# A change to a kernel

A Trainium2 kernel in Tile. Each change is traced through the code before it is run; then its result is given, and at the end why.

## The inputs

From the reference program:

~~~python
D_MODEL = 1024
BATCH = 1
SEQ = 512
DEPTH = 1
CHUNK = 64
ROPE_THETA = 10000.0
RMS_EPS = 1e-6
NEG_INF = -1e30
A_HEADS = 8
A_HEAD_DIM = 64
A_WIDTH = A_HEADS * A_HEAD_DIM
IDX_HEADS = 8
IDX_DIM = 64
IDX_ROPE_DIM = 32
TOPK_MAX = 256
SPARSE_Q_BLOCK = 32
B_HEADS = 8
B_NOPE_DIM = 64
B_ROPE_DIM = 32
B_QK_DIM = B_NOPE_DIM + B_ROPE_DIM
B_V_DIM = 64
B_WIDTH = B_HEADS * B_V_DIM
Q_LORA = 384
KV_LORA = 256
DENSE_Q_BLOCK = 128
D_MIX = A_WIDTH + B_WIDTH
IN_SPLITS = (A_WIDTH, A_WIDTH, A_WIDTH, A_WIDTH, IDX_HEADS * IDX_DIM, IDX_DIM, IDX_HEADS,
             Q_LORA, KV_LORA, B_ROPE_DIM, B_WIDTH)
D_IN = 4 * A_WIDTH + IDX_HEADS * IDX_DIM + IDX_DIM + IDX_HEADS + Q_LORA + KV_LORA + B_ROPE_DIM + B_WIDTH
kernel_name = "hybrid_dsa_mla_parallel_heads"
_drawn_inputs = setup_inputs
def setup_inputs(seed: int = 0) -> dict:
    key = jax.random.key(seed)
    ks = jax.random.split(key, 12)
    f32 = jnp.float32
    def gain(k, n):
        return 1.0 + 0.02 * jax.random.normal(k, (DEPTH, n), f32)
    x = jax.random.normal(ks[0], (BATCH, SEQ, D_MODEL), f32)
    norm_gain = gain(ks[1], D_MODEL)
    w_in = jax.random.normal(ks[2], (DEPTH, D_MODEL, D_IN), f32) * D_MODEL ** -0.5
    a_q_norm = gain(ks[3], A_HEAD_DIM)
    a_k_norm = gain(ks[4], A_HEAD_DIM)
    b_q_latent_norm = gain(ks[5], Q_LORA)
    b_kv_latent_norm = gain(ks[6], KV_LORA)
    w_uq = jax.random.normal(ks[7], (DEPTH, Q_LORA, B_HEADS * B_QK_DIM), f32) * Q_LORA ** -0.5
    w_ukv = jax.random.normal(ks[8], (DEPTH, KV_LORA, B_HEADS * (B_NOPE_DIM + B_V_DIM)), f32) * KV_LORA ** -0.5
    b_q_norm = gain(ks[9], B_QK_DIM)
    b_k_norm = gain(ks[10], B_QK_DIM)
    w_out = jax.random.normal(ks[11], (DEPTH, D_MIX, D_MODEL), f32) * D_MIX ** -0.5
    return {"x": x, "norm_gain": norm_gain, "w_in": w_in, "a_q_norm": a_q_norm,
            "a_k_norm": a_k_norm, "b_q_latent_norm": b_q_latent_norm,
            "b_kv_latent_norm": b_kv_latent_norm, "w_uq": w_uq, "w_ukv": w_ukv,
            "b_q_norm": b_q_norm, "b_k_norm": b_k_norm, "w_out": w_out}
def setup_inputs(seed=0):
    import zlib
    import numpy as np
    out = dict(_drawn_inputs(seed))
    spreads = {}
    factors = {'norm_gain': 6.317,
     'a_q_norm': 8.0,
     'a_k_norm': 8.0,
     'b_q_latent_norm': 8.0,
     'b_kv_latent_norm': 8.0,
     'b_q_norm': 8.0,
     'b_k_norm': 8.0}
    for name, (base, spread) in spreads.items():
        noise = np.random.default_rng([zlib.crc32(name.encode()), seed]).standard_normal(out[name].shape)
        drawn = base * np.exp(spread * noise) if base else spread * noise
        out[name] = __import__('jax').numpy.asarray(drawn.astype(out[name].dtype))
    for name, factor in factors.items():
        out[name] = (out[name] * factor).astype(out[name].dtype)
    return out
~~~

## The kernel

This version passes the check below.

~~~python
from contextlib import ExitStack
import numpy as np
import concourse.bass as bass
import concourse.tile as tile
from concourse import mybir
from concourse._compat import with_exitstack
F32 = mybir.dt.float32
F32R = mybir.dt.float32r
AF = mybir.ActivationFunctionType
OP = mybir.AluOpType
AX = mybir.AxisListType
S = 512
D = 1024
NT = S // 128
EPS = 1e-6
NEG = -1e30
TOPK = 128
COL = {"q_a": 0, "k_a": 512, "v_a": 1024, "g_a": 1536, "q_i": 2048, "k_i": 2560,
       "c_q": 2632, "c_kv": 3016, "k_rope": 3272, "g_b": 3304}
def constants():
    pos = np.arange(S, dtype=np.float32)
    def table(d):
        half = d // 2
        freqs = np.power(10000.0, -np.arange(half) * 2.0 / d).astype(np.float32)
        ang = (pos[:, None] * freqs[None, :]).astype(np.float64)
        c, s = np.cos(ang), np.sin(ang)
        t = np.stack([np.concatenate([c, c], 1), np.concatenate([-s, s], 1)], 1)
        return t.reshape(NT, 128, 2, d).transpose(1, 2, 0, 3).reshape(128, -1).astype(np.float32)
    q = np.arange(128)
    mask = np.where((q[None, :] // 64) <= (q[:, None] // 64), 0.0, NEG).astype(np.float32)
    wide = np.concatenate([np.zeros((128, 384), np.float32), mask], 1)
    return np.ascontiguousarray(
        np.concatenate([table(64), table(32), np.eye(128, dtype=np.float32), wide], 1))
@with_exitstack
def layer(ctx: ExitStack, tc: tile.TileContext, x, norm_gain, w_in, a_q_norm, a_k_norm, b_q_latent,
          b_kv_latent, w_uq, w_ukv, b_q_norm, b_k_norm, w_out, cst, out):
    nc = tc.nc
    P = ctx.enter_context(tc.tile_pool(name="sb", bufs=1))
    PS = ctx.enter_context(tc.tile_pool(name="ps", bufs=1, space=bass.MemoryType.PSUM))
    ctx.enter_context(tc.manual_schedule(engines={mybir.EngineType.PE}))
    BUFS = {"tmp": 5, "sml": 24, "b8": 4, "qk8": 4, "V": 2, "gm": 11, "bk": 4, "bq": 4, "pt2": 4, "pt1": 4, "wst": 3, "wh": 9,
            "wl": 9, "z0": 2, "z1": 2, "z2": 2, "z3": 2, "m8": 4}
    def sb(tag, shape, dt=F32, name=None):
        return P.tile(list(shape), dt, name=name or tag, tag=tag, bufs=BUFS[tag])
    def tmp(shape=(128, 512)):
        return sb("tmp", shape)
    def small(n):
        return sb("sml", (128, n))
    BANKS = {"mm": 3, "tr": 2, "sc": 2, "pv": 1}
    def psum(tag):
        return PS.tile([128, 512], F32, name=tag, tag=tag, bufs=BANKS[tag])
    def f32(ap):
        return ap.bitcast(F32)
    def rows(ap, n):
        return bass.AP(tensor=ap.tensor, offset=ap.offset, ap=[[0, 128], [1, n]])
    def tok(t):
        return slice(t * 128, t * 128 + 128)
    clock = [0.0]
    waiting = []
    def matmul(o, l, r, start, stop):
        nc.tensor.matmul(o, l, r, start=start, stop=stop)
        clock[0] += max(r.shape[-1], 128) * 0.417
    def transpose(o, i, idn):
        nc.tensor.transpose(o, i, idn)
        clock[0] += 107.0
    def later(ns, fn):
        waiting.append((clock[0] + ns, len(waiting), fn))
    def tick():
        while True:
            due = [w for w in waiting if w[0] <= clock[0]]
            if not due:
                return
            w = min(due, key=lambda e: e[:2])
            waiting.remove(w)
            w[2]()
    def settle():
        while waiting:
            w = min(waiting, key=lambda e: e[:2])
            waiting.remove(w)
            w[2]()
    def run(g):
        for _ in g:
            tick()
    def take(g, n):
        for _ in range(n):
            if next(g, None) is None:
                return
            yield 1
    def weave(*streams):
        live = [[g, n, 0] for g, n in streams]
        while live:
            s = min(live, key=lambda e: e[2] / e[1])
            if next(s[0], None) is None:
                live.remove(s)
            s[2] += 1
            tick()
    def low(g, offset):
        while True:
            with tc.high_priority(offset=-offset):
                if next(g, None) is None:
                    return
            yield 1
    def mm3(o, lh, ll, rh, rl, first, last):
        matmul(o, lh, rh, first, False)
        matmul(o, lh, rl, False, False)
        matmul(o, ll, rh, False, last)
    def mm2(o, l, rh, rl, first, last):
        matmul(o, l, rh, first, False)
        matmul(o, l, rl, False, last)
    xv = x.rearrange("(t p) d -> p t d", p=128)
    xin = [sb("qk8", (128, 2, D), name=f"xin{i}") for i in range(2)]
    ident = P.tile([128, 128], F32, name="ident")
    grow = tmp((16, 128))
    for t in range(NT):
        nc.sync.dma_start(xin[t // 2][:, t % 2], xv[:, t])
        if t == 1:
            nc.sync.dma_start(ident, cst[:, 768:896])
            nc.sync.dma_start(grow[0:8], norm_gain.rearrange("(k p) -> k p", p=128))
            nc.sync.dma_start(grow[8:11], b_q_latent.rearrange("(k p) -> k p", p=128))
            nc.sync.dma_start(grow[11:13], b_kv_latent.rearrange("(k p) -> k p", p=128))
    nhalf = P.tile([128, 8], F32, name="nhalf")
    nc.gpsimd.memset(nhalf, -0.5)
    ones = P.tile([128, 1], F32, name="ones")
    nc.gpsimd.memset(ones, 1.0)
    def rsqrt(dst, src):
        nc.gpsimd.tensor_tensor(dst, src, nhalf[:, :src.shape[-1]], op=OP.pow)
    AHEAD = 9
    A0 = 1
    X3 = 4
    X4 = 2
    IB = ("sc",)
    KT = (5, 3, 5, 6)
    I0, I1, I2 = 10, 6, 18
    SK = (1, 0, 0, 0, 1, 0)
    copies, used = [], [0]
    def first(ins, m=3):
        for c in copies[used[0] + 1 + m:]:
            tc.add_manual_dep(c.ins, ins.ins.name, mybir.DependencyInfo(
                mybir.DependencyClass.NoSync, mybir.DependencyReason.DATA), reason="order")
    NB, NK, LQ = 15, 6, 10000
    plan, where, done = [], {}, []
    IN = {"q_a": 0, "k_a": 512, "v_a": 1024, "g_a": 1536, "q_i": 2048, "g_b": 3304}
    def weight(name, eng="P"):
        part = None
        if "/" in name:
            name, part = name.split("/")
        if name in IN:
            w, k0, k1, c, n = w_in, 0, 8, IN[name], 512
        elif name == "c_q":
            w, k0, k1, c, n = w_in, 0, 8, 2632, 384
        elif name == "c_kv":
            w, k0, k1, c, n = w_in, 0, 8, 3016, 256
        elif name[:3] == "ukv":
            w, k0, k1, c, n = w_ukv, 0, 2, 512 * int(name[3]), 512
        elif name[:2] == "uq":
            w, k0, k1, c, n = w_uq, 0, 3, 384 * int(name[2]), 384
        else:
            k0, k1 = {"ob": (4, 8), "oa": (0, 3), "oz": (3, 4)}[name[:2]]
            w, c, n = w_out, 512 * int(name[2]), 512
        ks = list(range(k0, k1))
        if part:
            a, b = part.split(":")
            ks = ks[int(a):int(b)]
        for i, k in enumerate(ks):
            where[name, k - k0] = len(plan)
            plan.append((w, k, c, n, eng[i % len(eng)]))
    def chunk(w, k, c, n, eng):
        st = sb("wst", (128, n))
        nc.sync.dma_start(st, w[k * 128:(k + 1) * 128, c:c + n])
        h = sb("wh", (128, n), F32R)
        l = sb("wl", (128, n), F32R)
        copies.append(nc.scalar.copy(h, st))
        (nc.gpsimd if eng == "P" else nc.vector).tensor_tensor(l, st, f32(h), op=OP.subtract)
        return h, l
    def wt(name, i):
        j = where[name, i]
        used[0] = max(used[0], j)
        while len(done) < min(len(plan), j + AHEAD):
            done.append(chunk(*plan[len(done)]))
        return done[j]
    weight("q_i", "P")
    weight("c_kv", "P")
    weight("c_q", "P")
    for n in ("g_b/0:2", "ukv0", "g_b/2:3", "uq0", "g_b/3:5", "ukv1", "g_b/5:6", "uq1", "g_b/6:8"):
        weight(n, "PPD")
    for n in ("g_a", "q_a", "k_a", "v_a", "ob0", "ob1", "oa0", "oa1", "oz0", "oz1"):
        weight(n)
    def tok_jobs(name, nk, lh, ll, n, tiles, use):
        def job(t):
            def step(a, k):
                h, l = wt(name, k)
                mm3(a[:, :n], lh(k)[:, tok(t)], ll(k)[:, tok(t)], h[:, :n], l[:, :n], k == 0, k == nk - 1)
            return nk, step, lambda a: use(t, a)
        return [job(t) for t in tiles]
    def feat_jobs(name, nk, rh, rl, tiles, use):
        def job(c, m):
            def step(a, k):
                h, l = name(k) if callable(name) else wt(name, k)
                mm3(a[:m], h[:, c:c + m], l[:, c:c + m], rh(k), rl(k), k == 0, k == nk - 1)
            return nk, step, lambda a: use((c, m), a)
        return [job(c, m) for c, m in tiles]
    def stream(jobs, group=2, banks=("mm",), skew=True):
        order, start = [], 0
        for i, (nk, _, _) in enumerate(jobs):
            s = start if skew else start - start % nk
            order += [(s + k, i, k) for k in range(nk)]
            start += nk / group
        acc = {}
        for _, i, k in sorted(order):
            nk, step, use = jobs[i]
            if k == 0:
                acc[i] = psum(banks[i % len(banks)])
            step(acc[i], k)
            if k == nk - 1:
                use(acc.pop(i))
            yield 1
    wst = sb("qk8", (128, 8, 104), name="smw")
    wv = w_in.rearrange("(k p) c -> p k c", p=128)
    nc.sync.dma_start(wst[:, :, 0:32], wv[:, :, 3272:3304])
    nc.sync.dma_start(wst[:, :, 32:104], wv[:, :, 2560:2632])
    SWH, SWL = sb("V", (128, 8, 104), F32R, "swh"), sb("V", (128, 8, 104), F32R, "swl")
    gains = P.tile([128, 13], F32, name="gains")
    XH = [sb("b8", (128, 4, S), F32R, f"xh{i}") for i in range(2)]
    XL = [sb("b8", (128, 4, S), F32R, f"xl{i}") for i in range(2)]
    def xh(k):
        return XH[k // 4][:, k % 4]
    def xl(k):
        return XL[k // 4][:, k % 4]
    for t in range(NT):
        xt = xin[t // 2][:, t % 2]
        r = small(4)
        sq = tmp(), tmp()
        nc.scalar.activation(sq[0], xt[:, 0:512], AF.Square, accum_out=r[:, 0:1])
        nc.vector.tensor_tensor_reduce(sq[1], xt[:, 512:], xt[:, 512:], 1.0, 0.0, OP.mult, OP.add, r[:, 1:2])
        nc.vector.tensor_tensor(r[:, 2:3], r[:, 0:1], r[:, 1:2], op=OP.add)
        nc.vector.tensor_scalar(r[:, 2:3], r[:, 2:3], 1.0 / D, EPS, op0=OP.mult, op1=OP.add)
        rsqrt(r[:, 3:4], r[:, 2:3])
        nc.vector.tensor_scalar(xt, xt, r[:, 3:4], None, op0=OP.mult)
    nc.scalar.copy(SWH, wst)
    nc.gpsimd.tensor_tensor(SWL, wst, f32(SWH), op=OP.subtract)
    gp = psum("pv")
    transpose(gp[:, :13], grow[:13], ident[:13, :13])
    nc.scalar.copy(gains, gp[:, :13])
    xb = {}
    def x_turn(t):
        hf = t // 2
        if t % 2 == 0:
            xb[hf] = [psum(b) for b in (("mm", "tr", "sc", "tr"), ("sc", "mm", "mm", "pv"))[hf]]
        for k in range(8):
            c = (k % 2) * 256 + (t % 2) * 128
            transpose(xb[hf][k // 2][:, c:c + 128], xin[hf][:, t % 2, k * 128:k * 128 + 128], ident)
        for k in range(8 if t % 2 else 0):
            p = xb[hf][k // 2][:, (k % 2) * 256:(k % 2) * 256 + 256]
            h, l = [f(k)[:, hf * 256:hf * 256 + 256] for f in (xh, xl)]
            nc.scalar.activation(h, p, AF.Copy, scale=gains[:, k:k + 1])
            nc.vector.scalar_tensor_tensor(l, p, gains[:, k:k + 1], f32(h), op0=OP.mult, op1=OP.subtract)
    cs32 = P.tile([128, 2, NT, 32], F32, name="cs32")
    nc.sync.dma_start(cs32, cst[:, 512:768])
    wide = P.tile([128, 512], F32, name="wide")
    nc.sync.dma_start(wide, cst[:, 896:1408])
    gb = P.tile([128, 2, 96], F32, name="gb")
    nc.sync.dma_start(gb[:, 0], rows(b_q_norm, 96))
    nc.sync.dma_start(gb[:, 1], rows(b_k_norm, 96))
    ga = P.tile([128, 2, 64], F32, name="ga")
    nc.sync.dma_start(ga[:, 0], rows(a_q_norm, 64))
    nc.sync.dma_start(ga[:, 1], rows(a_k_norm, 64))
    def table(dst, raw, g, d):
        h = d // 2
        nc.gpsimd.tensor_tensor(dst[:, 0], raw[:, 0], g[:, None, :].to_broadcast([128, NT, d]), op=OP.mult)
        for a, b in ((0, h), (h, 0)):
            nc.gpsimd.tensor_tensor(dst[:, 1, :, a:a + h], raw[:, 1, :, a:a + h],
                                    g[:, None, b:b + h].to_broadcast([128, NT, h]), op=OP.mult)
    TB = [P.tile([128, 2, NT, 32], F32, name=f"tb{i}") for i in range(2)]
    TA = [P.tile([128, 2, NT, 64], F32, name=f"ta{i}") for i in range(2)]
    gqk = P.tile([128, 64], F32, name="gqk")
    def tables():
        raw = tmp((128, 2, NT, 64))
        nc.sync.dma_start(raw, cst[:, 0:512])
        for i in range(2):
            table(TB[i], cs32, gb[:, i, 64:96], 32)
        nc.gpsimd.tensor_tensor(gqk, gb[:, 0, 0:64], gb[:, 1, 0:64], op=OP.mult)
        for i in range(2):
            table(TA[i], raw, ga[:, i], 64)
    def halves(ap):
        return ap.rearrange("p h (s d) -> p h s d", s=2)
    def rope_mul(m1, m2, src, tab, t, heads, d):
        h = d // 2
        nc.vector.tensor_tensor(
            halves(m2), halves(src)[:, :, ::-1, :],
            tab[:, 1, t].rearrange("p (s d) -> p s d", s=2)[:, None].to_broadcast([128, heads, 2, h]), op=OP.mult)
        nc.vector.tensor_tensor(m1, src, tab[:, 0, t][:, None, :].to_broadcast([128, heads, d]), op=OP.mult)
    def split(h, l, p):
        nc.scalar.copy(h, p)
        return nc.vector.tensor_tensor(l, p, f32(h), op=OP.subtract)
    sm = P.tile([128, NT, 104], F32, name="sm")
    KIH = sb("z3", (128, S), F32R, "kih")
    KIL = sb("z3", (128, S), F32R, "kil")
    def use_small(_, a):
        st = tmp()
        nc.scalar.copy(st[:104], a[:104])
        def turn():
            p = psum("tr")
            for t in range(NT):
                transpose(p[:, t * 104:t * 104 + 104], st[:104, tok(t)], ident[:104, :104])
            nc.scalar.copy(sm.rearrange("p t c -> p (t c)"), p[:, :416])
            kid = tmp((128, NT, 128))
            k4 = kid.rearrange("p t (u d) -> p t u d", u=2)
            m = tmp((128, 2, NT, 32))
            src = sm[:, :, 32:64]
            nc.vector.tensor_tensor(m[:, 0], src, cs32[:, 0], op=OP.mult)
            nc.vector.tensor_tensor(halves(m[:, 1]), halves(src)[:, :, ::-1, :], halves(cs32[:, 1]), op=OP.mult)
            for u in range(2):
                nc.vector.tensor_tensor(k4[:, :, u, 0:32], m[:, 0], m[:, 1], op=OP.add)
                nc.vector.tensor_copy(k4[:, :, u, 32:64], sm[:, :, 64:96])
            def turn2():
                p = psum("tr")
                for t in range(NT):
                    transpose(p[:, tok(t)], kid[:, t], ident)
                split(KIH, KIL, p)
            later(3500, turn2)
        later(1500, turn)
    cq, ckv, cqs, ckvs = [], [], [], []
    def latent(a, gcol, hl, sqs, tag):
        h = sb(tag, (128, S), F32R, "lath")
        l = sb(tag, (128, S), F32R, "latl")
        sq = tmp()
        g = gains[:, gcol + len(hl):gcol + len(hl) + 1]
        nc.scalar.activation(sq, a, AF.Square)
        nc.scalar.activation(h, a, AF.Copy, scale=g)
        nc.vector.scalar_tensor_tensor(l, a, g, f32(h), op0=OP.mult, op1=OP.subtract)
        if sqs:
            nc.gpsimd.tensor_tensor(sqs[0], sqs[0], sq, op=OP.add)
        else:
            sqs.append(sq)
        hl.append((h, l))
    def lat_q(_, a):
        latent(a, 8, cq, cqs, "gm")
    def lat_kv(_, a):
        latent(a, 11, ckv, ckvs, "pt2")
    for t in (0, 1, 2):
        x_turn(t)
    sm_acc = psum("mm")
    def small_step(hf, k):
        c = slice(hf * 256, hf * 256 + 256)
        mm3(sm_acc[:104, c], SWH[:, k], SWL[:, k], xh(k)[:, c], xl(k)[:, c], k == 0, k == 7)
    for k in range(8):
        small_step(0, k)
        if k == X3:
            x_turn(3)
    HALF = slice(0, 64), slice(64, 128)
    QI = [sb("qk8", (128, 4, 384), F32R, f"qi{u}") for u in range(2)]
    def use_qi(t, a):
        q = tmp()
        q3 = q.rearrange("p (h d) -> p h d", h=8)
        m = tmp((128, 8, 32))
        first(nc.scalar.copy(q, a))
        rope_mul(q3[:, :, 0:32], m, q3[:, :, 0:32], cs32, t, 8, 32)
        nc.gpsimd.tensor_tensor(q3[:, :, 0:32], q3[:, :, 0:32], m, op=OP.add)
        def turn():
            p = psum("tr")
            for h in range(4):
                transpose(p[:, tok(h)], q[:, tok(h)], ident)
            p3 = p.rearrange("p (h c) -> p h c", h=4)
            for u in range(2):
                a, b = QI[u][HALF[u], :, tok(t - 1)], QI[u][HALF[1 - u], :, tok(t - 1)]
                split(a, b, p3[HALF[u]])
        later(3500, turn)
    qi_ = stream(tok_jobs("q_i", 8, xh, xl, 512, [1, 2, 3], use_qi), 3, skew=True)
    run(take(qi_, X4))
    for k in range(8):
        small_step(1, k)
        run(take(qi_, 1))
    use_small(None, sm_acc)
    run(qi_)
    tables()
    dve = [None]
    masks = {0: wide[:, 384:512]}
    ACC = {t: P.tile([128, (t + 1) * 128], F32, name=f"acc{t}") for t in (1, 2, 3)}
    def index():
        for t in (3, 2, 1):
            n = (t + 1) * 128
            acc = masks[t] = ACC[t]
            for h in range(8):
                u = h % 2
                p = psum(IB[h % len(IB)])
                matmul(p[:, :n], QI[u][:, h // 2, tok(t - 1)], KIH[:, :n], True, False)
                matmul(p[:, :n], QI[u][HALF[u], h // 2, tok(t - 1)], KIL[HALF[u], :n], False, True)
                r = tmp()
                nc.scalar.activation(r[:, :n], p[:, :n], AF.Relu)
                w = sm[:, t, 96 + h:97 + h]
                if h == 0:
                    nc.vector.tensor_scalar(acc, r[:, :n], w, None, op0=OP.mult)
                else:
                    nc.vector.scalar_tensor_tensor(acc, r[:, :n], w, acc, op0=OP.mult, op1=OP.add)
                yield 1
            dve[0] = nc.vector.scalar_tensor_tensor(acc, acc, 512 ** -0.5, wide[:, 512 - n:], op0=OP.mult, op1=OP.add).ins
    def topk():
        for _ in range(TOPK // 8):
            for t in (3, 2, 1):
                with tc.issue_after(dve[0]):
                    m = sb("m8", (128, 8))
                    nc.vector.max(m, masks[t])
                    dve[0] = nc.vector.match_replace(masks[t], m, masks[t], -3e38).ins
                yield 1
        for t in (1, 2, 3):
            nc.vector.tensor_scalar(masks[t], masks[t], -2e38, NEG, op0=OP.is_gt, op1=OP.mult)
    ix = index()
    lkv = stream(feat_jobs("c_kv", 8, xh, xl, [(0, 128), (128, 128)], lat_kv), 2, ("pv", "mm"), SK[1])
    lq = stream(feat_jobs("c_q", 8, xh, xl, [(0, 128), (128, 128), (256, 128)], lat_q), 3, skew=SK[2])
    run(take(lkv, I0))
    weave((lkv, 16 - I0), (take(ix, I1), I1))
    weave((take(lq, I2), I2), (ix, 24 - I1))
    tk = topk()
    rl = P.tile([128, 8], F32, name="rl")
    rl2 = P.tile([128, 8], F32, name="rl2")
    kr = P.tile([128, NT, 32], F32, name="kr")
    kb = P.tile([128, NT], F32, name="kb")
    def latent_scales():
        pss = psum("mm")
        for i, s in enumerate((cqs[0], ckvs[0])):
            for t in range(NT):
                nc.tensor.matmul(pss[:, 4 * i + t:4 * i + t + 1], s[:, tok(t)], ones, start=True, stop=True)
        t8 = small(8)
        nc.vector.tensor_scalar(t8[:, 0:4], pss[:, 0:4], 1.0 / 384, EPS, op0=OP.mult, op1=OP.add)
        nc.vector.tensor_scalar(t8[:, 4:8], pss[:, 4:8], 1.0 / 256, EPS, op0=OP.mult, op1=OP.add)
        rsqrt(rl, t8)
        nc.vector.scalar_tensor_tensor(rl2, rl, 1.0 / 96, rl, op0=OP.mult, op1=OP.mult)
    weave((lq, 24 - I2), (take(tk, KT[0]), KT[0]))
    gA, gB = [], []
    def gate_jobs(name, res):
        def use(_, a):
            g = sb("gm", (128, S), name="gate")
            nc.scalar.activation(g, a, AF.Tanh, scale=0.5)
            dve[0] = nc.vector.scalar_tensor_tensor(g, g, 1.0, a, op0=OP.add, op1=OP.mult).ins
            nc.gpsimd.tensor_scalar(g, g, 0.5, 0.0, op0=OP.mult, op1=OP.add)
            res.append(g)
        return feat_jobs(name, 8, xh, xl, [(i * 128, 128) for i in range(4)], use)
    gb_ = stream(gate_jobs("g_b", gB), 4, ("tr", "tr", "pv", "mm"), SK[3])
    later(4500, latent_scales)
    weave((take(gb_, 8), 8), (take(tk, KT[1]), KT[1]))
    settle()
    sq = tmp((128, 2, NT, 32))
    ssr = small(4)
    src = sm[:, :, 0:32]
    nc.scalar.activation(sq[:, 0], src, AF.Square)
    nc.vector.tensor_reduce(ssr, sq[:, 0], axis=AX.X, op=OP.add)
    nc.vector.tensor_scalar(kb, ssr, 1.0 / 96, EPS, op0=OP.mult, op1=OP.add)
    nc.vector.tensor_tensor(kr, src, TB[1][:, 0], op=OP.mult)
    nc.vector.tensor_tensor(halves(sq[:, 1]), halves(src)[:, :, ::-1, :], halves(TB[1][:, 1]), op=OP.mult)
    nc.vector.tensor_tensor(kr, kr, sq[:, 1], op=OP.add)
    KST, VB, QST = {}, {}, {}
    nqb = P.tile([128, NT, 8], F32, name="nqb")
    def up_kv(hf):
        K = KST[hf] = sb("qk8", (128, NT, 4, 96), name="kst")
        V = VB[hf] = sb("V", (128, NT, 4, 128), F32R, "vb")
        def use(t, a):
            a3 = a.rearrange("p (h d) -> p h d", h=4)
            sq = tmp((128, 4, 64))
            r = small(8)
            nc.scalar.activation(sq, a3[:, :, 0:64], AF.Square)
            nc.scalar.activation(V[:, t, :, 0:64], a3[:, :, 64:128], AF.Copy, scale=rl[:, 4 + t:5 + t])
            nc.scalar.copy(K[:, t, :, 0:64], a3[:, :, 0:64])
            nc.vector.tensor_reduce(r[:, 0:4], sq, axis=AX.X, op=OP.add)
            nc.vector.tensor_scalar(r[:, 0:4], r[:, 0:4], rl2[:, 4 + t:5 + t], kb[:, t:t + 1], op0=OP.mult, op1=OP.add)
            nc.vector.scalar_tensor_tensor(V[:, t, :, 64:128], a3[:, :, 64:128], rl[:, 4 + t:5 + t],
                                           f32(V[:, t, :, 0:64]), op0=OP.mult, op1=OP.subtract)
            rsqrt(r[:, 4:8], r[:, 0:4])
            nc.gpsimd.tensor_tensor(K[:, t, :, 64:96], kr[:, t][:, None, :].to_broadcast([128, 4, 32]),
                                    r[:, 4:8][:, :, None].to_broadcast([128, 4, 32]), op=OP.mult)
            nc.vector.tensor_scalar(r[:, 0:4], r[:, 4:8], rl[:, 4 + t:5 + t], None, op0=OP.mult)
            nc.vector.tensor_tensor(K[:, t, :, 0:64], K[:, t, :, 0:64],
                                    r[:, 0:4][:, :, None].to_broadcast([128, 4, 64]), op=OP.mult)
        yield from stream(tok_jobs(f"ukv{hf}", 2, lambda k: ckv[k][0], lambda k: ckv[k][1], 512, range(NT), use), 1, ("sc",))
    def up_q(hf):
        Q = QST[hf] = sb("qk8", (128, NT, 4, 96), name="qst")
        def use(t, a):
            a3 = a[:, :384].rearrange("p (h d) -> p h d", h=4)
            sq = tmp((128, 4, 96))
            r = small(8)
            m = tmp((128, 4, 32))
            nc.scalar.activation(sq, a3, AF.Square)
            rope_mul(Q[:, t, :, 64:96], m, a3[:, :, 64:96], TB[0], t, 4, 32)
            nc.vector.tensor_tensor(Q[:, t, :, 0:64], a3[:, :, 0:64], gqk[:, None, :].to_broadcast([128, 4, 64]), op=OP.mult)
            nc.vector.tensor_reduce(r[:, 0:4], sq, axis=AX.X, op=OP.add)
            nc.vector.tensor_scalar(r[:, 0:4], r[:, 0:4], rl2[:, t:t + 1], EPS, op0=OP.mult, op1=OP.add)
            rsqrt(r[:, 4:8], r[:, 0:4])
            nc.vector.tensor_scalar(nqb[:, t, hf * 4:hf * 4 + 4], r[:, 4:8], rl[:, t:t + 1], -(96 ** -0.5),
                                    op0=OP.mult, op1=OP.mult)
            nc.gpsimd.tensor_tensor(Q[:, t, :, 64:96], Q[:, t, :, 64:96], m, op=OP.add)
        yield from stream(tok_jobs(f"uq{hf}", 3, lambda k: cq[k][0], lambda k: cq[k][1], 384, range(NT), use), 1, ("sc",))
    def up(hf):
        yield from up_kv(hf)
        yield from up_q(hf)
    weave((up(0), 20), (take(gb_, 12), 12), (take(tk, KT[2]), KT[2]))
    weave((up(1), 20), (gb_, 12), (take(tk, KT[3]), KT[3]))
    PTB = [[(0, 0), (0, 1), (0, 2), (0, 3)], [(1, 1), (1, 2), (1, 3), (3, 3)], [(2, 2), (2, 3)]]
    def attention(heads, turn, score, mask, nq, V, gate, finish):
        Z, PT, OV = {}, {}, {}
        def qk(h, t):
            n = (t + 1) * 128
            sc = psum("sc")
            score(h, t, sc[:, :n], n)
            z = Z[h, t] = sb(f"z{t}", (128, n))
            r = small(4)
            dve[0] = nc.vector.tensor_tensor_reduce(z, sc[:, :n], mask(t), nq(h, t), 3e38, OP.add, OP.min, r[:, 0:1]).ins
            nc.scalar.activation(z, z, AF.Exp, bias=r[:, 0:1], scale=-1.0, accum_out=r[:, 1:2])
            nc.vector.reciprocal(r[:, 2:3], r[:, 1:2])
            if t == 3:
                nc.gpsimd.tensor_scalar(z, z, r[:, 2:3], 0.0, op0=OP.mult, op1=OP.add)
            else:
                nc.scalar.activation(z, z, AF.Copy, scale=r[:, 2:3])
        def pt(h, b):
            p = psum("tr")
            n = len(PTB[b]) * 128
            for i, (j, t) in enumerate(PTB[b]):
                transpose(p[:, tok(i)], Z[h, t][:, tok(j)], ident)
            tag = "pt2" if n == 512 else "pt1"
            ph, pl = sb(tag, (128, n), F32R, "ph"), sb(tag, (128, n), F32R, "pl")
            split(ph, pl, p[:, :n])
            PT[h, b] = ph, pl
        def pv(h, part):
            v = [V(h, j) for j in range(NT)]
            if part == 0:
                OV[h] = psum("pv")
                mm2(OV[h], v[0], *PT[h, 0], True, False)
                return
            o = OV[h]
            h1, l1 = PT[h, 1]
            mm2(o[:, 128:], v[1], h1[:, :384], l1[:, :384], False, False)
            mm2(o[:, 256:], v[2], *PT[h, 2], False, False)
            mm2(o[:, 384:], v[3], h1[:, 384:], l1[:, 384:], False, True)
            if h % 2 == 0:
                OV["ov"] = tmp()
            ov = OV["ov"]
            d, s = (slice(0, 64), slice(64, 128)) if h % 2 == 0 else (slice(64, 128), slice(0, 64))
            nc.scalar.copy(ov[d], o[s])
            nc.vector.tensor_tensor(ov[d], o[d], ov[d], op=OP.add)
            if h % 2:
                eng = nc.vector if not turn and h == n - 1 else nc.gpsimd
                eng.tensor_tensor(ov, ov, gate(h // 2), op=OP.mult)
                mh, ml = finish(h // 2)
                nc.scalar.copy(mh, ov)
                eng.tensor_tensor(ml, ov, f32(mh), op=OP.subtract)
        a, n = heads[0], heads[-1] + 1
        def ops(i):
            yield qk, i, 3
            if turn:
                yield turn, i + 1, 2
            yield pv, i - 2, 0
            yield qk, i, 2
            yield pt, i - 1, 0
            if turn:
                yield turn, i + 1, 1
            yield pv, i - 2, 1
            yield qk, i, 1
            yield pt, i - 1, 1
            yield qk, i, 0
            if turn:
                yield turn, i + 1, 0
            yield pt, i - 1, 2
        def drain():
            h = n - 1
            for f, h, x in ((pv, h - 1, 0), (pt, h, 2), (pv, h - 1, 1), (pt, h, 1), (pt, h, 0), (pv, h, 0), (pv, h, 1)):
                yield f, h, x
        for i in range(a, n + 1):
            for f, h, x in ops(i) if i < n else drain():
                if a <= h < n:
                    f(h, x)
                    yield 1
    BT = {}
    def turn_b(h, w):
        src, ts = (KST, range(NT)) if w == 2 else (QST, (2 * w, 2 * w + 1))
        n = len(ts) * 128
        p = psum("tr")
        for i, t in enumerate(ts):
            transpose(p[:96, tok(i)], src[h // 4][:, t, h % 4], ident)
        a, b = [sb("bk" if w == 2 else "bq", (96, n), F32R, x) for x in ("bh", "bl")]
        split(a, b, p[:96, :n])
        BT[h, w] = a, b
    def score_b(h, t, o, n):
        (qh, ql), (kh, kl) = BT[h, t // 2], BT[h, 2]
        mm3(o, qh[:, tok(t % 2)], ql[:, tok(t % 2)], kh[:, :n], kl[:, :n], True, True)
    MB = {}
    def finish_b(p):
        MB[p] = [sb("bk" if p == 3 else "gm", (128, S), F32R, x) for x in ("mbh", "mbl")]
        return MB[p]
    att_b = attention(range(8), turn_b, score_b, lambda t: wide[:, 512 - (t + 1) * 128:], lambda h, t: nqb[:, t, h:h + 1],
                      lambda h, j: VB[h // 4][:, j, h % 4], lambda p: gB[p], finish_b)
    A = {}
    nqa = P.tile([128, NT, 8], F32, name="nqa")
    def proj(name, tab):
        def use(t, a):
            q, m = tmp((128, 8, 64)), tmp((128, 8, 64))
            r = small(16)
            nc.scalar.copy(q, a.rearrange("p (h d) -> p h d", h=8))
            nc.scalar.activation(m, q, AF.Square)
            nc.vector.tensor_reduce(r[:, 0:8], m, axis=AX.X, op=OP.add)
            nc.vector.tensor_scalar(r[:, 0:8], r[:, 0:8], 1.0 / 64, EPS, op0=OP.mult, op1=OP.add)
            rsqrt(r[:, 8:16], r[:, 0:8])
            rope_mul(q, m, q, tab, t, 8, 64)
            nc.gpsimd.tensor_tensor(q, q, m, op=OP.add)
            if name == "q_a":
                dve[0] = nc.vector.tensor_scalar(nqa[:, t], r[:, 8:16], -0.125, None, op0=OP.mult).ins
            else:
                dve[0] = nc.vector.tensor_tensor(q, q, r[:, 8:16][:, :, None].to_broadcast([128, 8, 64]), op=OP.mult).ins
            def turn():
                p = psum("tr")
                q2 = q.rearrange("p h d -> p (h d)")
                for i in range(4):
                    transpose(p[:, tok(i)], q2[:, tok(i)], ident)
                if name not in A:
                    A[name] = [sb("qk8", (128, 4, S), F32R, name + x) for x in "hl"]
                H, L = A[name]
                split(H[:, :, tok(t)], L[:, :, tok(t)], p.rearrange("p (h c) -> p h c", h=4))
            later(LQ, turn)
        return tok_jobs(name, 8, xh, xl, 512, range(NT), use)
    VA = {}
    def proj_v():
        def use(t, a):
            a3 = a.rearrange("p (h d) -> p h d", h=8)
            if t % 2 == 0:
                VA[t // 2] = sb("V", (128, 2, 8, 128), F32R, "va")
            v = VA[t // 2][:, t % 2]
            dve[0] = split(v[:, :, 0:64], v[:, :, 64:128], a3).ins
        return tok_jobs("v_a", 8, xh, xl, 512, range(NT), use)
    fb = stream(gate_jobs("g_a", gA) + proj("q_a", TA[0]) + proj("k_a", TA[1]) + proj_v(), skew=SK[4])
    for w in (2, 1, 0):
        run(take(fb, 2))
        turn_b(0, w)
    run(take(fb, 2))
    weave((take(att_b, 84), 84), (take(fb, 56), 56), (take(tk, NB), NB))
    weave((att_b, 16), (take(fb, 16), 16))
    weave((take(fb, 16), 16), (take(tk, NK), NK))
    weave((take(fb, 24), 24), (tk, 48 - sum(KT) - NB - NK))
    MAH = sb("b8", (128, 4, S), F32R, "mah")
    MAL = sb("b8", (128, 4, S), F32R, "mal")
    def score_a(h, t, o, n):
        g, r = h // 2, slice(64 * (h % 2), 64 * (h % 2) + 64)
        (qh, ql), (kh, kl) = A["q_a"], A["k_a"]
        mm3(o, qh[r, g, tok(t)], ql[r, g, tok(t)], kh[r, g, :n], kl[r, g, :n], True, True)
    att_a = attention(range(8), None, score_a, lambda t: masks[t], lambda h, t: nqa[:, t, h:h + 1],
                      lambda h, j: VA[j // 2][:, j % 2, h], lambda p: gA[p], lambda p: (MAH[:, p], MAL[:, p]))
    OB = [sb("b8", (128, NT, 512), name="ob") for _ in range(2)]
    ov_ = out.rearrange("(t p) d -> p t d", p=128)
    for c in range(2):
        for t in range(NT):
            nc.sync.dma_start(OB[c][:, t], xv[:, t, c * 512:c * 512 + 512])
    def out_part(name, nk, mh, ml, last=False):
        jobs = []
        for c in range(2):
            def use(t, a, c=c):
                nc.vector.tensor_tensor(OB[c][:, t], a, OB[c][:, t], op=OP.add)
                if last:
                    nc.sync.dma_start(ov_[:, t, c * 512:c * 512 + 512], OB[c][:, t])
            jobs += tok_jobs(f"{name}{c}", nk, mh, ml, 512, range(NT), use)
        yield from stream(jobs, skew=SK[5])
    weave((fb, 8), (take(att_a, A0), A0))
    weave((take(att_a, 61 - A0), 61 - A0), (out_part("ob", 4, lambda k: MB[k][0], lambda k: MB[k][1]), 32))
    weave((att_a, 11), (out_part("oa", 3, lambda k: MAH[:, k], lambda k: MAL[:, k]), 18))
    run(out_part("oz", 1, lambda k: MAH[:, 3], lambda k: MAL[:, 3], True))
_INS = ["x", "norm_gain", "w_in", "a_q_norm", "a_k_norm", "b_q_latent_norm", "b_kv_latent_norm", "w_uq", "w_ukv",
        "b_q_norm", "b_k_norm", "w_out"]
def kernel(**inputs):
    import concourse.bacc as _bacc
    from concourse.bass_utils import run_bass_kernel_spmd as _run
    nc = _bacc.Bacc("TRN2", target_bir_lowering=False, num_devices=1)
    arrays, args = {}, []
    for name in _INS:
        a = np.ascontiguousarray(inputs[name])[0]
        arrays[f"in_{name}"] = a
        args.append(nc.dram_tensor(f"in_{name}", a.shape, mybir.dt.from_np(a.dtype), kind="ExternalInput").ap())
    c = constants()
    arrays["cst"] = c
    args.append(nc.dram_tensor("cst", c.shape, mybir.dt.from_np(c.dtype), kind="ExternalInput").ap())
    args.append(nc.dram_tensor("out", (S, D), F32, kind="ExternalOutput").ap())
    with tile.TileContext(nc, schedule_with_timeline_sim=True) as tc:
        layer(tc, *args)
    r = _run(nc, [arrays], core_ids=[0])
    return r.results[0]["out"].reshape(1, S, D)
~~~

## The check

Each version is built for the chip and then run in the instruction-level simulator with its race detector on. The run must end, and the outputs must be finite and agree with the reference within bounds. A version can fail by a data race, a semaphore race, a deadlock, NaN or inf, wrong values, a read of memory that it has not written, or a refusal by the build. The simulator fills memory that was never written with NaN and refuses most reads of bytes that still belong to an earlier tile. Tile gives a tile its slot at its first write; tiles of one tag take their slots in the order in which the code first writes them, while other ready work may be reordered; a deadlock over slots is found when the kernel is built. The race detector takes semaphore waits and drains, with what follows from them, as order. Queue order serves between TensorE's matmuls and transposes, except in the row-tile case below; on another engine it does not order a compute instruction's write after an earlier compute instruction's read, whatever the distance. It also counts as data races, when nothing orders them, two engines on one PSUM bank and 32-partition quadrant, reads included; two matmuls from different row tiles of one tiling mode into one bank and quadrant; and two Pool instructions in which different Q7 cores both read or both write the same 16 partitions, the cores being counted from each operand's start partition. A wait on an engine's compute instruction covers its earlier compute instructions. Most reads of SBUF or PSUM bytes last written under another tensor's name are refused, padding included.

## Change 1, to the kernel above

~~~diff
--- before.py
+++ after.py
@@ -125,9 +125,9 @@
     def rsqrt(dst, src):
         nc.gpsimd.tensor_tensor(dst, src, nhalf[:, :src.shape[-1]], op=OP.pow)
     AHEAD = 9
-    A0 = 1
+    A0 = 2
     X3 = 4
-    X4 = 2
+    X4 = 0
     IB = ("sc",)
     KT = (5, 3, 5, 6)
     I0, I1, I2 = 10, 6, 18
~~~

### Trace

1. Hunk by hunk.
   - `A0 = 1` to `A0 = 2`: feeds `weave((fb, 8), (take(att_a, A0), A0))` and `take(att_a, 61 - A0)`. Touches tags `sc`, `z2`, `z3`, `sml` and the order of TensorE work near the end.
   - `X4 = 2` to `X4 = 0`: feeds `run(take(qi_, X4))`. Touches the interleave of `q_i` matmuls with `small_step(1, k)`, tags `mm`, `tr`, `tmp`, and the `later` queue.

2. `X4`, generator mechanics. `take(qi_, 0)` loops over `range(0)` and ends, so `run` does nothing. The loop of eight then takes `qi_` steps 0–7 instead of 2–9, and `run(qi_)` takes 8–23. The total stays 24.

3. Order inside `qi_`, starts 0, 2.67, 5.33: index 0 is j0k0, 3 is j1k0, 9 is j2k0, 14 is j0k7, 20 is j1k7, 23 is j2k7. The `mm` tag has 3 banks: `xb[0][0]`, then two in `xb[1]`, then `sm_acc`, then the three `qi_` accumulators. Can an accumulator starve? The first two take the banks of `xb[1]`, free after `x_turn(3)`'s copies, which come at `k == X3` in the first loop. The third first writes at index 9. It formerly preceded `use_small`; now it follows `nc.scalar.copy(st[:104], a[:104])`, which releases `sm_acc`. The wait only gets easier.

4. Do the deferred turns change order, and with it the `tmp` and `tr` sequence? A step costs 3 × 213.5 ≈ 640 ns, four transposes 428. From `use_small` as 0:
   - New: step 10 ends at 1921 and the small `turn` fires (due 1500), clock 2349, `turn2` due 5849. Step 14 ends at 4910: `use_qi(1)`, due 8410. Step 16 at 6190 fires `turn2`, clock 6618. Step 19 at 8539 fires the turn of tile 1. Steps 20 and 23 run `use_qi(2)` and `use_qi(3)`.
   - Old: `turn` after 12, `use_qi(1)` at 14, `turn2` after 18, tile 1's turn after 19, then 20 and 23.
   
   The sequence st, kid/m, q1/m1, `turn2`, turn 1, q2/m2, q3/m3 is identical, so five `tmp` slots and two `tr` banks see the same order.

5. After `run(qi_)`, turns 2 and 3 remain. Tile 2's is due 13107 with the clock at 11528, 1579 ns away; the old figures were 11826 and 10247, again 1579. Both fire within `run(take(lkv, I0))`, ten steps or 6400 ns, before `index()` reads `QI` for tile 3.

6. Weights: `wt` fills to `j + AHEAD` when a step runs, and step order within `qi_` is unchanged, so `where`, `used`, `copies` and the edges drawn by `first` are the same. Could chunk 9's wait on chunk 0 block the early `st` copy? Chunk 0's last reader is j2k0 at step 9, which itself waits for the `st` copy to release `sm_acc`'s bank; but the manual schedule lists only TensorE, so on ScalarE the ready `st` copy may be reordered ahead of chunk 9's copy; step 10 reads chunk 3, already within the nine `wh`/`wl` slots. No cycle forms.

7. `small_step(1, 0)` with start true clears bits in `sm_acc`'s bank after half 0 is complete; the later half writes other columns, and the `qi_` matmuls write other banks. Its data are ready through `x_turn(3)`, already emitted.

8. `A0`: the extra early op. `ops(0)` yields `qk(0,3)`, then `qk(0,2)` once out-of-range heads are skipped. The weave emits fb, `qk(0,3)`, four fb steps, then `qk(0,2)`. Two `sc` banks cover both; `z2` has two slots, and attention B has ended.

9. Are `A["k_a"]`, `A["q_a"]` and `masks[2]` written by then? Job 11, the last of `k_a`, ends at time 51, index 4 + 2·47 = 98. Its turn is due 10000 ns later, at most 16 steps on, index 114. The preceding weave runs fb to index 119, so the turns are emitted. `tk` there has 48 − 19 − 15 − 6 = 8 yields left and runs to exhaustion, so the final `is_gt` pass is emitted too. `nqa[:, 2]` dates from `q_a`.

10. Next weave: 59 ops against 32, cumulative still 61. Op counts are 4, 7, then nine per head; `pv(5,1)` is the fifth of i = 7, 11 + 45 + 5 = 61, so `MAH[:, 0:3]` precedes `oa`. `ob` reads `MB` and `OB`, not `MAH`. No `finish` moves ahead of the `OB` loads, so the `b8` order holds.

11. Weighing: both edits shift TensorE order without changing any tag's first-write order. The riskiest new access is `qk(0,2)`'s read of `kh`, closed by `later(LQ, turn)` falling due by index 114. A pass is forecast.

Verdict before the run: it passes the check (chance of passing: 95 in 100).

### Result

The version passed the check.

## Why change 1 passed

A near version deadlocked:

~~~text
DeadlockException: Deadlock detected!
Tile ob_3225 (needed by I-3227, InstDMACopy from kernel.py::647) is waiting for a slot of tag 'b8' of pool 'sb' (bufs=4); all of that tag's slots are held by xh0_85, xh1_86, xl0_87, xl1_88.
Tile mm_378 (needed by I-379, InstMatmult from kernel.py::61) is waiting for a slot of tag 'mm' (without tag= or offset=, a tile's tag is its name) of pool 'ps' (bufs=3); all of that tag's slots are held by mm_196, mm_247, mm_323.
Tile wst_348 (needed by I-349, InstDMACopy from kernel.py::169) is waiting for a slot of tag 'wst' (without tag= or offset=, a tile's tag is its name) of pool 'sb' (bufs=3); all of that tag's slots are held by wst_305, wst_314, wst_330.
[cut]
~~~

From that version to this one:

~~~diff
--- before.py
+++ after.py
@@ -126,7 +126,7 @@
         nc.gpsimd.tensor_tensor(dst, src, nhalf[:, :src.shape[-1]], op=OP.pow)
     AHEAD = 9
-    A0 = 1
+    A0 = 2
     X3 = 4
-    X4 = 4
+    X4 = 0
     IB = ("sc",)
     KT = (5, 3, 5, 6)
~~~

The riskiest place is `psum("mm")`, with `"mm": 3`. First writes run: one bank in `xb[0]`, two in `xb[1]`, `sm_acc`, then the three `q_i` accumulators. The third accumulator must reuse `sm_acc`'s slot, so its first matmul, `qi_` index 9 (j2k0), must follow the last `small_step(1, k)` in the manually scheduled TensorE order.

Here `run(take(qi_, X4))` takes nothing and the loop takes indices 0 to 7. Index 9 is reached in `run(qi_)`, after `use_small(None, sm_acc)`.

With `X4 = 4` the loop takes indices 4 to 11. Index 9 falls at k = 5, ahead of `small_step(1, 6)` and `small_step(1, 7)`. Its bank waits for `sm_acc`, whose remaining matmuls sit behind it on TensorE. The message agrees: `mm_378`, needed by a matmul, waits while `mm_196`, `mm_247` and `mm_323` hold all three slots. They are likely `sm_acc` and the first two accumulators; it does not name them so. The `wst` and `b8` waits likely follow from the stall.

The deciding rule is slot order by first write, stated in the check, together with the code's PE manual schedule. The old `X4 = 2` put index 9 at k = 7, after the last small matmul. `A0` plays no visible part.

On a chip. No chip run of this version is shown, and a pass in the simulator leaves that open.

The trace in hindsight. The deciding step is 3: it finds that the third `q_i` accumulator inherits `sm_acc`'s bank and first writes at index 9, now after the copy that releases it. It does not work out the limit: index 9 must not precede `small_step(1, 7)`, so `X4` may be at most 2 (3 not run). Step 6 asks about chunk 9's wait for a slot of `wh` and `wl` and closes it; of the weight tags, the near message as printed shows only `wst`. The pass settles the doubts over `tmp`, `tr` and `b8` order for the build.

To carry over. When a change moves interleaved TensorE work under a manual schedule, find whose bank each new accumulator inherits and check that the previous holder's last matmul is issued before the newcomer's first.
